# A change to a kernel

A Trainium2 kernel in Tile. Each change is traced through the code before it is run; then its result is given, and at the end why.

## The inputs

From the reference program:

~~~python
D_MODEL = 1024
BATCH = 1
SEQ = 512
DEPTH = 1
DEC_BATCH = 1
DEC_SEQ = 64
PAST_LEN = 1024
CHUNK = 64
D_MIX = D_MODEL
N_HEADS = 8
HEAD_DIM = 64
ATTN_DIM = N_HEADS * HEAD_DIM
IDX_HEADS = 8
IDX_DIM = 64
TOPK_MAX = 256
CONV_DIM = D_MIX - ATTN_DIM
CONV_WIDTH = 31
D_FF = 4 * D_MODEL
Q_BLOCK = CHUNK
EPS = 1e-6
NEG_INF = -1e30
PROJ_SIZES = (ATTN_DIM, ATTN_DIM, ATTN_DIM, IDX_HEADS * IDX_DIM, IDX_DIM, IDX_HEADS, CONV_DIM, CONV_DIM)
PROJ_DIM = int(sum(PROJ_SIZES))
PROJ_SPLITS = tuple(int(v) for v in np.cumsum(PROJ_SIZES)[:-1])
kernel_name = "hybrid_dsa_conformer_stream_step"
_drawn_inputs = setup_inputs
def setup_inputs(seed: int = 0) -> dict:
    key = jax.random.key(seed)
    ks = jax.random.split(key, 24)
    nrm = lambda k, shape, scale: jax.random.normal(k, shape, jnp.float32) * scale
    return {
        "x_prompt": nrm(ks[0], (BATCH, SEQ, D_MODEL), 1.0),
        "x_sample": nrm(ks[1], (DEC_BATCH, DEC_SEQ, D_MODEL), 1.0),
        "c_prompt": nrm(ks[2], (BATCH, D_MODEL), 1.0),
        "c_sample": nrm(ks[3], (DEC_BATCH, D_MODEL), 1.0),
        "cache_k": nrm(ks[4], (DEPTH, DEC_BATCH, PAST_LEN, N_HEADS, HEAD_DIM), 1.0),
        "cache_v": nrm(ks[5], (DEPTH, DEC_BATCH, PAST_LEN, N_HEADS, HEAD_DIM), 1.0),
        "cache_kidx": nrm(ks[6], (DEPTH, DEC_BATCH, PAST_LEN, IDX_DIM), 1.0),
        "state_conv": nrm(ks[7], (DEPTH, DEC_BATCH, CONV_WIDTH - 1, CONV_DIM), 0.5),
        "w_ada": nrm(ks[8], (DEPTH, D_MODEL, 6 * D_MODEL), 0.5 * D_MODEL ** -0.5),
        "b_ada": nrm(ks[9], (DEPTH, 6 * D_MODEL), 0.02),
        "norm1_g": 1.0 + nrm(ks[10], (DEPTH, D_MODEL), 0.02),
        "w_in": nrm(ks[11], (DEPTH, D_MODEL, PROJ_DIM), D_MODEL ** -0.5),
        "conv_w": nrm(ks[12], (DEPTH, CONV_WIDTH, CONV_DIM), CONV_WIDTH ** -0.5),
        "conv_b": nrm(ks[13], (DEPTH, CONV_DIM), 0.02),
        "conv_ln_g": 1.0 + nrm(ks[14], (DEPTH, CONV_DIM), 0.02),
        "conv_ln_b": nrm(ks[15], (DEPTH, CONV_DIM), 0.02),
        "w_out": nrm(ks[16], (DEPTH, D_MIX, D_MODEL), D_MIX ** -0.5),
        "norm2_g": 1.0 + nrm(ks[17], (DEPTH, D_MODEL), 0.02),
        "w_ff1": nrm(ks[18], (DEPTH, D_MODEL, D_FF), D_MODEL ** -0.5),
        "w_ff2": nrm(ks[19], (DEPTH, D_FF, D_MODEL), D_FF ** -0.5),
        "final_g": 1.0 + nrm(ks[20], (D_MODEL,), 0.02),
    }
def setup_inputs(seed=0):
    import zlib
    import numpy as np
    out = dict(_drawn_inputs(seed))
    spreads = {}
    factors = {'cache_k': 3.119,
     'norm1_g': 2.803,
     'conv_b': 8.0,
     'conv_ln_g': 26.945,
     'conv_ln_b': 25.196,
     'norm2_g': 6.245,
     'final_g': 8.379}
    for name, (base, spread) in spreads.items():
        noise = np.random.default_rng([zlib.crc32(name.encode()), seed]).standard_normal(out[name].shape)
        drawn = base * np.exp(spread * noise) if base else spread * noise
        out[name] = __import__('jax').numpy.asarray(drawn.astype(out[name].dtype))
    for name, factor in factors.items():
        out[name] = (out[name] * factor).astype(out[name].dtype)
    return out
~~~

## The kernel

This version passes the check below. Parts that the changes do not touch are left out, as marked.

~~~python
from contextlib import ExitStack
import concourse.bass as bass
import concourse.tile as tile
from concourse import mybir
from concourse._compat import with_exitstack
FT = mybir.dt.float32
FR = mybir.dt.float32r
BF = mybir.dt.bfloat16
I32 = mybir.dt.int32
AF = mybir.ActivationFunctionType
OP = mybir.AluOpType
AX = mybir.AxisListType
D = 1024
NK = 8
SEQ, SAMP = 512, 64
TOK = SEQ + SAMP
HALF = TOK // 2
JS = (slice(0, HALF), slice(HALF, TOK))
LS = (slice(0, 320), slice(320, TOK))
LT = ((0, 128), (128, 128), (256, 64), (320, 128), (448, 128))
SEGS = (((0, HALF, 0),), ((0, SEQ - HALF, 0), (SEQ - HALF, HALF, 1)))
PAST = 1024
KEYS = PAST + SAMP
KH = KEYS // 2
CH = ((0, 512), (512, 1024), (1024, KEYS))
NKEY = (128, 256, 384, 512)
TOPS = 256
FF = 4096
NP_ = 4
KP = FF // 128 // NP_
W = 31
ADA = 10
VEC, PEC = (0, 3), (1, 2)
P = dict(PRW=30, TPE=5, CS0=43, KYW=5, TAP=2, T0=20, IDX=2, TKS=12, ATT=4, SMP=6, MOD=21, CPW=15, MODL=6, S0=4, KEYW=5, TAPW=8, SCW=14, MODW=20, QIW=6, CSW=16, TKW=9, TK2=2, TKP=2, ATW=6, SMW=6, TT=3, CN1=8, CN2=21, CN3=8, RT=3, CNW=17)
HALO = W - 1
UW = HALO + SEQ + HALO + SAMP
CW = UW - HALO
CT = CW // 3
RW = CT + 28
EPS = 1e-6
NEG = -1e30
SENT = -3e38
FMAX = 3.4028234663852886e38
BIG = 1e33
SLOPES = [2.0 ** -(h + 1) for h in range(8)]
C_Q, C_K, C_V, C_QI, C_KI, C_GA, C_GB = 0, 512, 1024, 1536, 2048, 2120, 2632
WI_SCALE = 0.3535533845424652 * 0.125
SH1, SC1, G1, SH2, SC2, G2 = range(6)
R_B, R_G1, R_G2, R_CB, R_LG, R_LB, R_N = 0, 48, 56, 64, 68, 72, 76
A, B, S = slice(0, 64), slice(64, 128), slice(SEQ, TOK)
def f(ap):
    return ap.bitcast(FT)
def pump(g, n):
    for _ in range(n):
        next(g, None)
def chain(*gs):
    for g in gs:
        yield from g
@with_exitstack
def step_kernel(ctx: ExitStack, tc: tile.TileContext, io):
    nc = tc.nc
    act, dve, pool, pe = nc.scalar, nc.vector, nc.gpsimd, nc.tensor
    def new_pool(stack, name, bufs=1):
        return stack.enter_context(tc.tile_pool(name=name, bufs=bufs, reuse_waits="tile"))
    cst = new_pool(ctx, "cst")
    wgt = new_pool(ctx, "wgt", 2)
    med = new_pool(ctx, "med", 8)
    sml = new_pool(ctx, "sml", 8)
    big = new_pool(ctx, "big", 13)
    ps = ctx.enter_context(tc.tile_pool(name="ps", bufs=1, space=bass.MemoryType.PSUM))
    def mt(shape, dt, name, tag="m", bufs=2):
        return med.tile(shape, dt, name=name, tag=tag, bufs=bufs)
    def bank(tag, bufs):
        return ps.tile([128, 512], FT, name="ps_" + tag, tag=tag, bufs=bufs)
    def p_acc():
        return bank("acc", 3)
    def p_lg():
        return bank("lg", 2)
    def p_tp():
        return bank("tp", 2)
    def p_av():
        return bank("av", 1)
    def copy_to(eng, out, in_, scale=None):
        if eng is act:
            act.activation(out, in_, AF.Copy, scale=1.0 if scale is None else scale)
        elif eng is pool:
            pool.tensor_scalar(out, in_, 1.0, 1.0, op0=OP.mult, op1=OP.mult)
        elif scale is None:
            eng.tensor_copy(out, in_)
        else:
            eng.tensor_scalar(out, in_, scale, None, op0=OP.mult)
    def sub(eng, out, a, b):
        eng.tensor_tensor(out, a, b, op=OP.subtract)
    x_p, x_s = io["x_prompt"][0], io["x_sample"][0]
    w_ada, w_in, w_out = io["w_ada"][0], io["w_in"][0], io["w_out"][0]
    w_ff1, w_ff2 = io["w_ff1"][0], io["w_ff2"][0]
    def xtile(i):
        return (x_p[128 * i:128 * i + 128], 128) if i < 4 else (x_s, SAMP)
    start = ExitStack()
    stp = new_pool(start, "start")
    rows = stp.tile([128, 128], FT, name="rows")
    crow = stp.tile([16, 128], FT, name="crow")
    for s, ap in enumerate((io["c_prompt"], io["c_sample"])):
        nc.sync.dma_start(crow[8 * s:8 * s + 8, :], ap.rearrange("o (n c) -> (o n) c", c=128))
    parts = [(R_B, io["b_ada"]), (R_G1, io["norm1_g"]),
             (R_G2, io["norm2_g"]), (R_CB, io["conv_b"]), (R_LG, io["conv_ln_g"]), (R_LB, io["conv_ln_b"])]
    xt = []
    for i in range(5):
        src, n = xtile(i)
        t = stp.tile([128, D], FT, name=f"xtok{i}")
        nc.sync.dma_start(t[:n], src)
        xt.append((t, n))
        for r, ap in parts[2 * i:2 * i + 2]:
            k = ap.shape[1] // 128
            nc.sync.dma_start(rows[r:r + k, :], ap.rearrange("o (n c) -> (o n) c", c=128))
    BLOCKS = ((0, 2), (2, 2), (4, 2), (6, 1), (7, 1))
    def load_block(b):
        f0, nf = BLOCKS[b]
        tiles = []
        for v in range(2):
            for kh in range(2):
                t = stp.tile([128, 4, 256], FT, name="ada", tag="ada", bufs=ADA)[:, :, :128 * nf]
                c0 = 1024 * v + 128 * f0
                nc.sync.dma_start(t, w_ada[512 * kh:512 * kh + 512, c0:c0 + 128 * nf].rearrange("(k p) c -> p k c", p=128))
                tiles.append(t)
        return tiles
    wraw = {}
    def load_w(name, src, r0, c0, n=128):
        raw = wgt.tile([128, NK, 128], FT, name="wraw", tag="wraw", bufs=3)
        nc.sync.dma_start(raw[:, :, :n], src[r0:r0 + 1024, c0:c0 + n].rearrange("(k p) c -> p k c", p=128))
        wraw[name] = (raw, n)
    def split_w(name, hi=None, lo=None, eng=pool):
        raw, n = wraw.pop(name)
        if hi is None:
            hi = wgt.tile([128, NK, 128], FR, name="whi", tag="whi", bufs=2)
            lo = wgt.tile([128, NK, 128], FR, name="wlo", tag="wlo", bufs=2)
        copy_to(act, hi[:, :, :n], raw[:, :, :n])
        sub(eng, lo[:, :, :n], raw[:, :, :n], f(hi[:, :, :n]))
        return hi, lo, n
    small = stp.tile([128, 2, 512], FT, name="small")
    pool.memset(small[:, 0], 0.0)
    pool.memset(small[:64, 1], 0.0)
    ada = [load_block(0)]
    load_w("ki", w_in, 0, C_KI, 72)
    for s in range(4):
        n = 8 if s < 3 else 7
        nc.sync.dma_start(small[32 * s:32 * s + n, 0], io["conv_w"][0][s:s + 4 * n - 3:4])
    nc.sync.dma_start(small[:W, 1], io["conv_w"][0])
    nc.sync.dma_start(small[32:32 + HALO, 1], io["state_conv"][0, 0])
    load_w("gb0", w_in, 0, C_GB)
    ada.append(load_block(1))
    load_w("ga0", w_in, 0, C_GA)
    for b in (2, 3, 4):
        ada.append(load_block(b))
    begin = ExitStack()
    begin.enter_context(tc.manual_schedule(engines={mybir.EngineType.PE, mybir.EngineType.Activation, mybir.EngineType.DVE}))
    ident = cst.tile([128, 128], FT, name="ident")
    par = cst.tile([128, 128], FT, name="par")
    ones = cst.tile([128, 128], FT, name="ones")
    onec = cst.tile([128, 128], FT, name="onec")
    eps = cst.tile([128, 1], FT, name="eps")
    jp = stp.tile([128, 128], FT, name="jp")
    pool.iota(jp, pattern=[[1, 128]], base=0, channel_multiplier=-1, allow_small_or_imprecise_dtypes=True)
    dve.tensor_scalar(ident, jp, 0.0, None, op0=OP.is_equal)
    pa = mt([128, 128], FT, "pa")
    dve.tensor_scalar(pa, jp, 64.0, None, op0=OP.is_equal)
    dve.tensor_scalar(par, jp, -64.0, None, op0=OP.is_equal)
    dve.tensor_tensor(par, par, pa, op=OP.add)
    dve.tensor_tensor(par, par, ident, op=OP.add)
    pool.memset(ones, 1.0)
    pool.memset(onec, 1.0 / 512.0)
    pool.memset(eps, EPS)
    cs = cst.tile([128, NK, 32], FT, name="cs")
    pool.memset(cs, 0.0)
    cols = cst.tile([128, 128], FT, name="cols")
    def columns():
        t = p_tp()
        pe.transpose(t[:, :16], crow, ident[:16, :16])
        for s in range(2):
            act.activation(cs[:, :, s], t[:, 8 * s:8 * s + 8], AF.Silu)
        t = p_tp()
        pe.transpose(t[:, :R_N], rows[:R_N, :], ident[:R_N, :R_N])
        copy_to(dve, cols[:, :R_N], t[:, :R_N])
    mod = cst.tile([128, 6, 2, 8], FT, name="mod")
    sel = cst.tile([128, 2, 2], FT, name="sel")
    iv = ident.rearrange("p (v h x) -> p v h x", h=2, x=32)
    dve.tensor_tensor(sel, iv[:, :, 0, 0:2], iv[:, :, 1, 0:2], op=OP.add)
    def mod_steps(g, f0, nf, operand):
        w = 128 * nf
        t = p_tp()
        for kk in range(4):
            for v in range(2):
                for kh in range(2):
                    r = 32 * (2 * v + kh)
                    pe.matmul(t[r:r + 32, :w], lhsT=cs[:, 4 * kh + kk, :], rhs=operand(v, kh, kk),
                              start=kk == 0, stop=kk == 3, tile_position=(0, r))
        m = mt([128, 512], FT, "modrow", "mr", 1)
        copy_to(act, m[:, :w], t[:, :w])
        yield P["MODL"]
        t = p_tp()
        for c in range(nf):
            pe.matmul(t[:, 4 * c:4 * c + 4], lhsT=m[:, 128 * c:128 * c + 128], rhs=sel, start=True, stop=True)
        r = slice(f0, f0 + nf)
        src = t[:, :4 * nf].rearrange("p (c v s) -> p v s c", v=2, s=2)
        def both(c0):
            return cols[:, None, c0:c0 + nf].to_broadcast([128, 2, nf])
# ... lines 207 to 211 left out
    ssq = cst.tile([128, 8], FT, name="ssq")
    hat = stp.tile([128, NK, TOK], FT, name="hat")
    def rms(i):
        t, n = xt[i]
        junk = mt([128, D], BF, "junk")
        r = ssq[:n, i:i + 1]
        act.activation(junk[:n], t[:n], AF.Square, accum_out=r)
        act.activation(r, r, AF.Sqrt, bias=eps[:n], scale=1.0 / D)
        dve.reciprocal(r, r)
        dve.tensor_scalar(t[:n], t[:n], r, None, op0=OP.mult)
    def turn_in(i):
        t, n = xt[i]
        for b in range(2):
            p = p_lg() if b else p_acc()
            for c in range(4):
                k = 4 * b + c
                pe.transpose(p[:, n * c:n * c + n], t[:n, 128 * k:128 * k + 128], ident[:n, :n])
            copy_to(act if b else dve, hat[:, 4 * b:4 * b + 4, 128 * i:128 * i + n],
                    p[:, :4 * n].rearrange("p (k c) -> p k c", k=4))
    hT = []
    def modulate(k):
        h = big.tile([128, 2, TOK], FR, name="h", tag="b")
        full = mt([128, TOK], FT, "hfull")
        for s, r in ((0, slice(0, SEQ)), (1, S)):
            a, b = mod[:, SC1, s, k:k + 1], mod[:, SH1, s, k:k + 1]
            act.activation(h[:, 0, r], hat[:, k, r], AF.Identity, scale=a, bias=b)
            dve.tensor_scalar(full[:, r], hat[:, k, r], a, b, op0=OP.mult, op1=OP.add)
        sub(dve, h[:, 1, :], full, f(h[:, 0, :]))
        hT.append(h)
    def mm3(out, w, src, cs_, first, last):
        hi, lo = w
        pe.matmul(out, lhsT=hi, rhs=src[:, 0, cs_], start=first, stop=False)
        pe.matmul(out, lhsT=hi, rhs=src[:, 1, cs_], start=False, stop=False)
        pe.matmul(out, lhsT=lo, rhs=src[:, 0, cs_], start=False, stop=last)
    behind = [None]
    raws, ready, side, flags = [], [], [], set()
    def w_cols(c0):
        return w_in[:, c0:c0 + 128].rearrange("(k p) c -> p k c", p=128)
    def w_rows(hf, mm):
        return w_out[512 * hf:512 * hf + 512, 256 * mm:256 * mm + 256].rearrange("(k p) c -> p k c", p=128)
    def f_rows(src, r0, c0):
        return src[r0:r0 + 1024, c0:c0 + 128].rearrange("(k p) c -> p k c", p=128)
# ... lines 254 to 263 left out
    def fetch():
        if order:
            raw = wgt.tile([128, 1024], FT, name="wraw", tag="wraw", bufs=3)
            src = order.pop(0)
            nc.sync.dma_start(raw.rearrange("p (k c) -> p k c", k=src.shape[1]), src)
            raws.append(raw)
    def split():
        if raws:
            raw = raws.pop(0)
            hi, lo = stay.pop(0)() if len(stay) > len(raws) + len(order) else [
                wgt.tile([128, 1024], FR, name=nm, tag=nm, bufs=2) for nm in ("whi", "wlo")]
            for c in (slice(0, 512), slice(512, 1024)):
                copy_to(act, hi[:, c], raw[:, c])
                behind[0] = pool.tensor_tensor(lo[:, c], raw[:, c], f(hi[:, c]), op=OP.subtract).ins
            ready.append((hi, lo))
    def take():
        fetch()
        w = ready.pop(0)
        split()
        return w
    def spawn(g, wait=1):
        side.append([wait, g])
    def tick():
        for e in list(side):
            e[0] -= 1
            if e[0] <= 0:
                try:
                    e[0] = next(e[1]) or 1
                except StopIteration:
                    side.remove(e)
    def until(cond):
        while not cond():
            tick()
    def mtile(evac):
        hi, lo = take()
        for j in range(2):
            t = p_acc()
            for k in range(NK):
                c = slice(128 * k, 128 * k + 128)
                mm3(t[:, :HALF], (hi[:, c], lo[:, c]), hT[k], JS[j], k == 0, k == NK - 1)
                tick()
            evac(j, t[:, :HALF], JS[j])
    def evac_stack(dst, scale):
        def go(j, p, cs_):
            copy_to(act, dst[A, 0, cs_], p[A], scale)
            copy_to(act, dst[B, 1, cs_], p[B], scale)
            for o, s, hi in ((dst[B, 0, cs_], A, dst[A, 0, cs_]), (dst[A, 1, cs_], B, dst[B, 1, cs_])):
                if scale is None:
                    sub(dve, o, p[s], f(hi))
                else:
                    dve.scalar_tensor_tensor(o, p[s], scale, f(hi), op0=OP.mult, op1=OP.subtract)
        return go
    kiw = mt([128, TOK], FT, "kiw")
    kip = big.tile([128, 2, TOK], FR, name="kip", tag="b")
    def evac_ki(j, p, cs_):
        copy_to(dve, kiw[:72, cs_], p[:72])
        copy_to(act, kip[A, 0, cs_], p[A])
        copy_to(act, kip[B, 0, cs_], p[A])
        sub(dve, kip[A, 1, cs_], p[A], f(kip[A, 0, cs_]))
        sub(dve, kip[B, 1, cs_], p[A], f(kip[A, 0, cs_]))
    banks = []
    fw = {}
    def first_w(m, eng):
        hl = [stp.tile([128, NK, 128], FR, name=f"fw{m}{z}") for z in range(2)]
        fw[m] = split_w(("ki", "gb0", "ga0")[m], *hl, eng=eng)
    def front(b):
        f0, nf = BLOCKS[b]
        g = mod_steps(0, f0, nf, lambda v, kh, kk: ada[b][2 * v + kh][:, kk, :])
        next(g)
        yield
        pump(g, 1)
        for k in range(f0, f0 + nf):
            modulate(k)
            yield
    def products(k, *ms):
        h = hT[k]
        for i in ((0, 1), (2,)):
            for m in ms:
                hi, lo, n = fw[m]
                for j in range(2):
                    t = banks[2 * m + j][:n, :HALF]
                    for z in i:
                        w, x = ((hi, 0), (lo, 0), (hi, 1))[z]
                        pe.matmul(t, lhsT=w[:, k, :n], rhs=h[:, x, JS[j]], start=k + z == 0, stop=k == NK - 1 and z == 2)
    cw = cst.tile([128, 4, W], FT, name="cw")
    us = cst.tile([128, 4, 32], FT, name="us")
    wcol = cst.tile([128, 128], FT, name="wcol")
    i4 = cst.tile([128, 32], FT, name="i4")
    def conv_setup():
        t = p_tp()
        for c in range(4):
            pe.transpose(t[:, 64 * c:64 * c + 64], small[:64, 1, 128 * c:128 * c + 128], ident[:64, :64])
        tv = t[:, :256].rearrange("p (c j) -> p c j", c=4)
        t = p_lg()
        for b in range(16):
            for s in range(4):
                pe.matmul(t[32 * s:32 * s + 32, 8 * b:8 * b + 8], lhsT=small[:, 0, 32 * b:32 * b + 32],
                          rhs=ident[:, 32 * s:32 * s + 8], start=True, stop=True, tile_position=(0, 32 * s), skip_group_check=True)
        yield
        copy_to(act, cw, tv[:, :, :W])
        copy_to(act, us[:, :, :HALO], tv[:, :, 32:32 + HALO])
        copy_to(act, wcol, t[:, :128])
        dve.tensor_tensor(i4, ident[:, 0:32], ident[:, 32:64], op=OP.add)
        dve.tensor_tensor(i4, i4, ident[:, 64:96], op=OP.add)
        dve.tensor_tensor(i4, i4, ident[:, 96:128], op=OP.add)
    fr = [front(b) for b in range(5)]
    act.activation(ssq[:, 7:8], eps, AF.Sqrt)
    rms(0)
    rms(1)
    for i in range(5):
        if i < 3:
            rms(i + 2)
        if i == 3:
            columns()
        turn_in(i)
    def step(*todo):
        if not banks:
            banks.extend([p_acc(), p_acc(), p_acc(), p_lg(), p_lg(), p_av()])
        for e in todo:
            if isinstance(e, int):
                next(fr[e])
            else:
                products(*e)
    next(fr[0])
    first_w(0, pool)
    next(fr[0])
    setup = conv_setup()
    next(setup)
    first_w(1, pool)
    step((0, 0), 0)
    next(setup, None)
    step((1, 0), (0, 1))
    first_w(2, dve)
    step(1, (1, 1), 1, 1, (0, 2), (1, 2), (2, 0, 1, 2), (3, 0))
    step(2, (3, 1), 2, 3, 2, (3, 2), 3, (4, 0, 1, 2))
    fetch()
    fetch()
    ckr = big.tile([128, 8, 2, 64], FT, name="ckr", tag="b")
    for s in range(2):
        nc.sync.dma_start(ckr[:, :, s, :], io["cache_kidx"][0, 0].rearrange("(n p) d -> p n d", p=128))
    step(4, (5, 0), 4)
    split()
    step((5, 1), (5, 2), (6, 0), (7, 0))
    for j in range(2):
        evac_ki(j, banks[j][:, :HALF], JS[j])
    step((6, 1), (7, 1), (6, 2), (7, 2))
    begin.close()
    start.close()
    mid = ExitStack()
    mdp = new_pool(mid, "mid")
    drm = mid.enter_context(tc.tile_pool(name="drm", bufs=1, space=bass.MemoryType.DRAM))
    def dt_(shape, dt, name):
        return mdp.tile(shape, dt, name=name, tag="d", bufs=7)
    def conv_pe(c):
        wd = dt_([128, 32, 32], FT, "wd")
        pool.tensor_tensor(wd, i4[:, None, :].to_broadcast([128, 32, 32]),
                           wcol[:, 32 * c:32 * c + 32, None].to_broadcast([128, 32, 32]), op=OP.mult)
        ud = drm.tile([128, UW + 4], FT, name="ud", tag="ud", bufs=2)
        nc.sync.dma_start(ud, u[c])
        uv = ud.rearrange("(g p) x -> p g x", p=32)
        rps = []
        for h in range(3):
            rps.append(dt_([128, 4, RW], FT, "rep"))
            for s in range(4):
                nc.sync.dma_start(rps[h][32 * s:32 * s + 32], uv[:, :, CT * h + s:CT * h + s + RW])
        yield P["CPW"]
        for h in range(3):
            t = p_av()
            for g in range(8):
                for cg in range(4):
                    pe.matmul(t[32 * cg:32 * cg + 32, :CT], lhsT=wd[:, 8 * cg + g, :], rhs=rps[h][:, cg, 4 * g:4 * g + CT],
                              start=g == 0, stop=g == 7, tile_position=(0, 32 * cg), skip_group_check=True)
                yield
            act.activation(yc[c][:, CT * h:CT * h + CT], t[:, :CT], AF.Identity, bias=cols[:, R_CB + c:R_CB + c + 1])
# ... lines 438 to 440 left out
    yc = [mdp.tile([128, CW], FT, name=f"yc{c}") for c in range(4)]
    def glu_evac(c):
        u[c] = mdp.tile([128, UW + 4], FT, name="u", tag="u", bufs=4)
        with tc.issue_after(behind[0]):
            pool.memset(u[c][:, :HALO], 0.0)
            pool.memset(u[c][:, UW:], 0.0)
            copy_to(pool, u[c][:, HALO + SEQ:HALO + SEQ + HALO], us[:, c, :HALO])
        sig = mt([128, TOK], FT, "sig", "m", 2)
        def evac_gb(j, p, cs_):
            act.activation(sig[:, cs_], p, AF.Sigmoid)
        def evac_ga(j, p, cs_):
            for a, b, s in SEGS[j]:
                o = HALO + HALF * j + a + HALO * s
                dve.tensor_tensor(u[c][:, o:o + b - a], p[:, a:b], sig[:, HALF * j + a:HALF * j + b], op=OP.mult)
        return evac_gb, evac_ga
    def conv_state(c):
        t = p_tp()
        for s, o in enumerate((SEQ, SEQ + HALO + SAMP)):
            pe.transpose(t[:HALO, 128 * s:128 * s + 128], u[c][:, o:o + HALO], ident)
        m = mt([128, 2, 128], FT, "cso")
        copy_to(act, m[:HALO], t[:HALO, :256].rearrange("p (s x) -> p s x", s=2))
        for s, nm in enumerate(("conv_prompt", "conv_sample")):
            nc.sync.dma_start(io[nm][0, 0][:, 128 * c:128 * c + 128], m[:HALO, s])
        yield
    def glu(c):
        evac_gb, evac_ga = glu_evac(c)
        mtile(evac_gb)
        mtile(evac_ga)
        spawn(conv_state(c), P["CSW"])
        flags.add(("glu", c))
    def conv_taps(c):
        for j in range(W):
            src, w = u[c][:, j:j + CW], cw[:, c, j:j + 1]
            if j == 0:
                dve.tensor_scalar(yc[c], src, w, cols[:, R_CB + c:R_CB + c + 1], op0=OP.mult, op1=OP.add)
            else:
                dve.scalar_tensor_tensor(yc[c], src, w, yc[c], op0=OP.mult, op1=OP.add)
            yield
# ... lines 479 to 482 left out
    qi = [big.tile([128, 2, TOK], FR, name="qi", tag="b") for _ in range(4)]
    diag = mdp.tile([128, 12, 128], FR, name="diag")
    kiwt = mdp.tile([128, 5, 72], FT, name="kiwt")
    wsc = mdp.tile([128, 4, 8], FT, name="wsc")
    wss = mdp.tile([128, 4], FT, name="wss")
    kic = [dt_([128, 1024], FR, "kic") for _ in range(2)]
    score = [None] + [mdp.tile([128, 512], FT, name="score", tag="pT", bufs=4)[:, :NKEY[i]] for i in (1, 2, 3)]
    dm = [mdp.tile([128, NKEY[i]], FR, name=f"dm{i}") for i in range(4)]
    def keys():
        t = p_tp()
        for i in range(5):
            n = 128 if i < 4 else SAMP
            pe.transpose(t[:n, 72 * i:72 * i + 72], kiw[:72, 128 * i:128 * i + n], ident[:72, :72])
        copy_to(act, kiwt[:, :4, :], t[:, :288].rearrange("p (i c) -> p i c", c=72))
        copy_to(act, kiwt[:SAMP, 4, :], t[:SAMP, 288:360])
        nc.sync.dma_start(io["kidx_prompt"][0, 0].rearrange("(i p) d -> p i d", p=128), kiwt[:, :4, :64])
        nc.sync.dma_start(io["kidx_sample"][0, 0], kiwt[:SAMP, 4, :64])
        dve.tensor_scalar(wsc, kiwt[:, :4, 64:72], WI_SCALE, None, op0=OP.mult)
        wv = kiwt[:SAMP, 4, 64:72].rearrange("p (a s) -> p a s", s=2)
# ... lines 502 to 504 left out
        for b in range(2):
            t = p_tp()
            for c in range(4):
                pe.transpose(t[:, 128 * c:128 * c + 128], ckr[:, 4 * b + c].rearrange("p a d -> p (a d)"), ident)
            r = slice(512 * b, 512 * b + 512)
            copy_to(act, kic[0][:, r], t)
# ... lines 511 to 514 left out
    def bump():
        qdone[0] += 1
        yield
    def scores():
        qis = dt_([128, 4, 2, SAMP], FR, "qis")
        sacc = dt_([128, KEYS], FT, "sacc")
        sful.append(big.tile([128, KH], FT, name="sful", tag="b"))
        def prompt(h):
            for i in (1, 2, 3):
                n = NKEY[i]
                t = p_lg()
                lhs = qi[h // 2][:, h % 2, 128 * i:128 * i + 128]
                pe.matmul(t[:, :n], lhsT=lhs, rhs=kip[:, 0, :n], start=True, stop=False)
                pe.matmul(t[:, :n], lhsT=lhs, rhs=kip[:, 1, :n], start=False, stop=True)
                r = mt([128, 512], FT, "relu")
                act.activation(r[:, :n], t[:, :n], AF.Relu)
                if h == 0:
# ... lines 532 to 537 left out
        def sample(p):
            r = dt_([128, KEYS], FT, "srelu")
            lhs = qis[:, p].rearrange("p s t -> p (s t)")
            for c, (a, b) in enumerate(CH):
                t = p_lg() if c < 2 else p_tp()
                for q in range(2):
                    rhs = kip[:, q, S] if c == 2 else kic[q][:, a:b]
# ... lines 545 to 551 left out
        def total():
            for a, b, bank_ in ((0, 512, p_lg), (512, KH, p_tp)):
                t = bank_()
                for s in range(2):
                    pe.matmul(t[64 * s:64 * s + 64, :b - a], lhsT=par[:, :64], rhs=sacc[:, KH * s + a:KH * s + b], start=True,
                              stop=True, tile_position=(0, 64 * s), skip_group_check=True)
                copy_to(act, sful[0][:, a:b], t[:, :b - a])
                yield 2
            spawn(topk_sample(sful[0]), 1)
# ... lines 561 to 573 left out
    def distance(i):
        n = NKEY[i]
        d = mdp.tile([128, 512], FT, name="dist", tag="pr", bufs=2)[:, :n]
        with tc.issue_after(behind[0]):
            pool.iota(d, pattern=[[-1, n]], base=128 * i, channel_multiplier=1, allow_small_or_imprecise_dtypes=True)
        act.activation(d, d, AF.Abs)
        return d
    last = [None]
    def topk_prompt():
        def steps(*ts):
            m8 = [sml.tile([128, 8], FT, name="m8", tag="m8") for _ in ts]
            for m, i in zip(m8, ts):
                dve.max(m, score[i])
            for m, i in zip(m8, ts):
                last[0] = dve.match_replace(score[i], m, score[i], SENT).ins
        def penalty(i):
            n = NKEY[i]
            pen = mt([128, 512], FT, "pen")
            dve.tensor_scalar(pen[:, :n], score[i], SENT, BIG, op0=OP.not_equal, op1=OP.mult)
            last[0] = dve.tensor_tensor(dm[i], pen[:, :n], distance(i), op=OP.add).ins
            flags.add(("dm", i))
# ... lines 595 to 604 left out
    bits = mdp.tile([128, 16, 3], I32, name="bits")
    low = [29, 27, 25, 24] + list(range(22, -1, -2))
    dms = []
    def topk_sample(sful):
        sg = mdp.tile([128, 24], FT, name="sg")
# ... lines 610 to 613 left out
        dms.append(big.tile([128, KEYS], FR, name="dms", tag="b"))
        gc = mdp.tile([128, 2, KH], BF, name="gc", tag="sp", bufs=1)
        eq, cum = gc[:, 0], gc[:, 1].bitcast(mybir.dt.int16)
        def swap(dst, src):
            for o, i in ((A, B), (B, A)):
                dve.tensor_scalar(dst[o], src[i], -1.0, None, op0=OP.mult)
        def count(thr, op):
            dve.tensor_scalar(cum, sful, thr, 0.0, op0=op, op1=OP.add, accum_out=cnt)
            swap(oth, cnt)
            sub(dve, cnt, cnt, oth)
# ... lines 624 to 647 left out
        count(th, OP.is_gt)
        dve.tensor_scalar(eq, sful, th, None, op0=OP.is_equal)
        dve.tensor_scalar(cnt, cnt, -1.0, float(TOPS), op0=OP.mult, op1=OP.add)
        yield
# ... lines 652 to 657 left out
        for s, r in enumerate((A, B)):
            pool.iota(cum[r], pattern=[[-1, KH]], base=PAST - KH * s, channel_multiplier=1)
        dve.tensor_scalar(sful, eq, 0.0, BIG, op0=OP.is_equal, op1=OP.mult)
        act.activation(cum, cum, AF.Abs)
        dve.tensor_tensor(sful, sful, cum, op=OP.add)
# ... lines 663 to 668 left out
    qbd = mdp.tile([128, 4, 2, 128], FR, name="qbd")
    ksn = mdp.tile([128, 4, 2, SAMP], FR, name="ksn")
    vsn = mdp.tile([SAMP, 512], FT, name="vsn")
    st = {}
    def qkv(p):
# ... lines 674 to 676 left out
        def evac_q(j, t, cs_):
            n = HALF if j == 0 else SEQ - HALF
            r = slice(HALF * j, HALF * j + n)
            for s, (own, oth) in enumerate(((A, B), (B, A))):
                copy_to(act, qd[s][own, 0, r], t[own, :n], 0.125)
                copy_to(act, qd[s][oth, 0, r], t[own, :n], 0.125)
                dve.scalar_tensor_tensor(qd[s][own, 1, r], t[own, :n], 0.125, f(qd[s][own, 0, r]), op0=OP.mult, op1=OP.subtract)
                copy_to(act, qd[s][oth, 1, r], f(qd[s][own, 1, r]))
                if j:
                    o = qbd[own, p, :, 64 * s:64 * s + 64]
                    copy_to(act, o[:, 0], t[own, n:HALF], 0.125)
                    dve.scalar_tensor_tensor(o[:, 1], t[own, n:HALF], 0.125, f(o[:, 0]), op0=OP.mult, op1=OP.subtract)
        def evac_k(j, t, cs_):
            n = HALF if j == 0 else SEQ - HALF
            r = slice(HALF * j, HALF * j + n)
            copy_to(act, kst[A, 0, r], t[A, :n])
            copy_to(act, kst[B, 1, r], t[B, :n])
            sub(dve, kst[B, 0, r], t[A, :n], f(kst[A, 0, r]))
            sub(dve, kst[A, 1, r], t[B, :n], f(kst[B, 1, r]))
            if j:
                copy_to(act, ksn[:, p, 0], t[:, n:HALF])
                sub(dve, ksn[:, p, 1], t[:, n:HALF], f(ksn[:, p, 0]))
            copy_to(act, kv[:, 0, cs_], t)
        def evac_v(j, t, cs_):
            copy_to(act, kv[:, 1, cs_], t)
        def tokens(z):
            t = p_tp()
            for i in range(4):
                pe.transpose(t[:, 128 * i:128 * i + 128], kv[:, z, 128 * i:128 * i + 128], ident)
            m = mdp.tile([128, 4, 128], FT, name="kvtok", tag="kv", bufs=2) if z else mt([128, 4, 128], FT, "ktok")
            copy_to(act, m.rearrange("p i c -> p (i c)"), t)
            nm = ("k", "v")[z]
            nc.sync.dma_start(io[nm + "_prompt"][0, 0].rearrange("(i p) h d -> p i (h d)", p=128)[:, :, pc], m)
            if z:
                vtok.append(m)
            yield 2
            t = p_tp()
            pe.transpose(t[:SAMP, :128], kv[:, z, S], ident)
            o = vsn[:, pc] if z else mt([SAMP, 128], FT, "kvs")
            copy_to(act, o, t[:SAMP, :128])
            nc.sync.dma_start(io[nm + "_sample"][0, 0].rearrange("t h d -> t (h d)")[:, pc], o)
            if z == 0:
                st[p] = (qd, kst, vtok[0])
# ... lines 720 to 729 left out
    def attn_prompt(p):
# ... lines 731 to 734 left out
        mixT[p] = big.tile([128, 2, TOK], FR, name="mix", tag="b")
        units = [(i, s) for i in range(4) for s in range(2)]
        prob, probT = {}, {}
        def logits(x):
            i, s = units[x]
            n = NKEY[i]
            t = p_lg()
            for z in range(2):
                pe.matmul(t[:, :n], lhsT=qd[s][:, z, 128 * i:128 * i + 128], rhs=kst[:, s, :n], start=z == 0, stop=False)
            pe.matmul(t[:, :n], lhsT=diag[:, 2 * p + s, :], rhs=dm[i], start=False, stop=True)
            prob[x] = pt = mdp.tile([128, 512], FT, name="prob", tag="pr", bufs=2)
            m = sml.tile([128, 4], FT, name="mx", tag="mx")
            dve.tensor_reduce(m[:, 0:1], t[:, :n], axis=AX.X, op=OP.max, negate=True)
            act.activation(pt[:, :n], t[:, :n], AF.Exp, bias=m[:, 0:1], accum_out=m[:, 1:2])
            dve.reciprocal(m[:, 1:2], m[:, 1:2])
            pool.tensor_scalar(pt[:, :n], pt[:, :n], m[:, 1:2], 1.0, op0=OP.mult, op1=OP.mult)
        def turn(x):
            i, s = units[x]
            pt, t = prob.pop(x), p_tp()
            for c in range(i + 1):
                pe.transpose(t[:, 128 * c:128 * c + 128], pt[:, 128 * c:128 * c + 128], ident)
            probT[x] = mdp.tile([128, 512], FT, name="probT", tag="pT", bufs=4)
            copy_to(act, probT[x][:, :NKEY[i]], t[:, :NKEY[i]])
        def values(i):
            av = p_av()
            pts = [probT.pop(2 * i + s) for s in range(2)]
            for c in range(i + 1):
                for s in range(2):
                    pe.matmul(av[64 * s:64 * s + 64, :128], lhsT=vt[:, c, 64 * s:64 * s + 64],
                              rhs=pts[s][:, 128 * c:128 * c + 128], start=c == 0, stop=c == i, tile_position=(0, 64 * s),
                              skip_group_check=True)
            r = slice(128 * i, 128 * i + 128)
            copy_to(act, mixT[p][:, 0, r], av[:, :128])
            sub(dve, mixT[p][:, 1, r], av[:, :128], f(mixT[p][:, 0, r]))
# ... lines 769 to 779 left out
    def attn_sample(p):
        def load(nm, c):
            t = mdp.tile([128, 4, 128], FT, name="ct", tag="ct", bufs=2)
            src = io[nm][0, 0].rearrange("(i p) h d -> p i (h d)", p=128)
            nc.sync.dma_start(t, src[:, 4 * c:4 * c + 4, 128 * p:128 * p + 128])
            return t
        ck = [load("cache_k", c) for c in range(2)]
# ... lines 787 to 789 left out
        pt = mdp.tile([128, KEYS], FT, name="sprob", tag="sp", bufs=1)
        m = sml.tile([128, 8], FT, name="mx", tag="mx")
        kk = {2: ksn[:, p]}
        def kturn(c):
            t = p_tp()
            for i in range(4):
                pe.transpose(t[:, 128 * i:128 * i + 128], ck[c][:, i], ident)
            kk[c] = mdp.tile([128, 2, 512], FR, name="kT", tag="kT", bufs=1)
            copy_to(act, kk[c][:, 0], t)
            sub(dve, kk[c][:, 1], t, f(kk[c][:, 0]))
        def logits(c):
            a, b = CH[c]
            n = b - a
            t = p_lg()
            k = kk.pop(c)
            for x, (ql, kl) in enumerate(((0, 0), (0, 1), (1, 0))):
                pe.matmul(t[:, :n], lhsT=qbd[:, p, ql], rhs=k[:, kl], start=x == 0, stop=False)
            pe.matmul(t[:, :n], lhsT=diag[:, 8 + p, :], rhs=dms[0][:, a:b], start=False, stop=True)
            copy_to(act, pt[:, a:b], t[:, :n])
            dve.tensor_reduce(m[:, c:c + 1], t[:, :n], axis=AX.X, op=OP.max)
# ... lines 810 to 816 left out
        logits(2)
        dve.tensor_reduce(m[:, 3:4], m[:, :3], axis=AX.X, op=OP.max, negate=True)
        act.activation(pt, pt, AF.Exp, bias=m[:, 3:4], accum_out=m[:, 4:5])
        dve.reciprocal(m[:, 4:5], m[:, 4:5])
# ... lines 821 to 823 left out
        for b, (a, e) in enumerate(CH):
            t = p_tp()
            n = min(128, e - a)
            w = (e - a) // n
            for c in range(w):
                pe.transpose(t[:n, 128 * c:128 * c + 128], pt[:, a + n * c:a + n * c + n], ident)
            pT = mdp.tile([128, 512], FT, name="sprobT", tag="pT", bufs=4)
            copy_to(act if b else dve, pT[:n, :128 * w], t[:n, :128 * w])
# ... lines 832 to 834 left out
        for b, (pT, n, w) in enumerate(pTs):
            for c in range(w):
                for s in range(2):
                    lhs = cv[b][:, c, 64 * s:64 * s + 64] if b < 2 else vsn[:, 128 * p + 64 * s:128 * p + 64 * s + 64]
                    pe.matmul(av[64 * s:64 * s + 64, :64], lhsT=lhs, rhs=pT[:n, 128 * c + 64 * s:128 * c + 64 * s + 64],
                              start=b + c == 0, stop=b == 2, tile_position=(0, 64 * s), skip_group_check=True)
        copy_to(act, mixT[p][:, 0, S], av[:, :64])
        sub(dve, mixT[p][:, 1, S], av[:, :64], f(mixT[p][:, 0, S]))
        flags.add(("sample", p))
        yield
    def mod_rest():
        def load(g, fb):
            tl = []
            for v in range(2):
                t = mdp.tile([128, NK, 128], FT, name="ada2", tag="ada2", bufs=2)
                c0 = 2048 * g + 1024 * v + 128 * fb
                nc.sync.dma_start(t, w_ada[:, c0:c0 + 128].rearrange("(k p) c -> p k c", p=128))
                tl.append(t)
            return tl
# ... lines 854 to 862 left out
    def spread(acc, scale, dst, dg):
        t = p_tp()
        pe.matmul(t[:, 0:5], lhsT=ones, rhs=ones[:, 0:5], start=True, stop=True)
        for i in range(5):
            n = 128 if i < 4 else SAMP
            pe.matmul(t[:n, i:i + 1], lhsT=acc[:, 128 * i:128 * i + n], rhs=ones[:, 0:1], start=True, stop=True)
        r = sml.tile([128, 8], FT, name="rs", tag="rs", bufs=2)[:, :5]
        act.activation(r, t[:, :5], AF.Sqrt, bias=eps, scale=scale)
        dve.reciprocal(r, r)
        dgv = dg.rearrange("p (i c) -> p i c", i=5)
        dve.tensor_tensor(dgv, ident[:, None, :].to_broadcast([128, 5, 128]), r[:, :, None].to_broadcast([128, 5, 128]), op=OP.mult)
        yield P["CN3"]
        ta, tb = p_tp(), p_tp()
        pe.matmul(ta, lhsT=ones, rhs=dg[:, :SEQ], start=True, stop=True)
        pe.matmul(tb[:, :SAMP], lhsT=ones, rhs=dg[:, SEQ:TOK], start=True, stop=True)
        copy_to(act, dst[:, :SEQ], ta)
        copy_to(act, dst[:, S], tb[:, :SAMP])
        yield
    mixC = []
    def conv_norm():
        while "taps" not in flags:
            yield
        sm = mdp.tile([128, UW + 4], FT, name="csum", tag="u", bufs=4)
# ... lines 886 to 889 left out
        YR = ((0, SEQ, 0), (SEQ, TOK, SEQ + HALO))
        mean = [p_lg(), p_lg()]
        for (a, b, o), t in zip(YR, mean):
            pe.matmul(t[:, :b - a], lhsT=onec, rhs=sm[:, o:o + b - a], start=True, stop=True)
        s2 = mdp.tile([128, UW + 4], FT, name="csq", tag="u", bufs=4)
        for c in range(4):
# ... lines 896 to 908 left out
    def mix_conv():
        for c in range(4):
            m = big.tile([128, 2, TOK], FR, name="mixc", tag="b")
            copy_to(act, m[:, 0], yc[c][:, :TOK])
            sub(dve, m[:, 1], yc[c][:, :TOK], f(m[:, 0]))
            mixC.append(m)
    x1 = []
    def residual_in():
        for _ in range(4):
            x1.append(big.tile([128, 2, TOK], FT, name="x1", tag="b"))
        todo = [(b, i) for b in range(2) for i in range(5)]
        xs = []
        def load():
            if todo:
                b, i = todo.pop(0)
                src, n = xtile(i)
                t = dt_([128, 512], FT, "xre")
                nc.sync.dma_start(t[:n], src[:, 512 * b:512 * b + 512])
                xs.append((t, n))
        load()
        load()
        for b in range(2):
            for i in range(5):
                t, n = xs.pop(0)
                q = p_tp()
                for c in range(4):
                    pe.transpose(q[:, n * c:n * c + n], t[:n, 128 * c:128 * c + 128], ident[:n, :n])
                for kk in range(2):
                    copy_to(act if kk else dve, x1[2 * b + kk][:, :, 128 * i:128 * i + n],
# ... lines 938 to 941 left out
    def residual(t, r, m, g):
        xm = x1[m // 2][:, m % 2]
        for s, a, b in ((0, r.start, min(r.stop, SEQ)), (1, max(r.start, SEQ), r.stop)):
            if a < b:
                dve.scalar_tensor_tensor(xm[:, a:b], t[:, a - r.start:b - r.start], mod[:, g, s, m:m + 1], xm[:, a:b],
                                         op0=OP.mult, op1=OP.add)
# ... lines 948 to 965 left out
    def prepare():
# ... lines 967 to 974 left out
        for h in range(8):
            pool.tensor_scalar(diag[:, h, :], ident, -SLOPES[h], 1.0, op0=OP.mult, op1=OP.mult)
        yield 4
        for p in range(4):
            for s in range(2):
                r = slice(64 * s, 64 * s + 64)
                pool.tensor_scalar(diag[r, 8 + p, :], ident[r], -SLOPES[2 * p + s], 1.0, op0=OP.mult, op1=OP.mult)
        yield
    def samples():
        for p in range(4):
            yield from attn_sample(p)
    def convs_pe():
        for c in PEC:
            while "scores" not in flags or ("glu", c) not in flags:
                yield
            yield 8
            yield from conv_pe(c)
    def convs():
        taps = [conv_taps(c) for c in range(4)]
        yield P["S0"]
        for _ in range(P["T0"]):
# ... lines 996 to 1004 left out
        flags.add("taps")
    with tc.manual_schedule(engines={mybir.EngineType.PE}):
        spawn(prepare(), P["PRW"])
        spawn(keys(), P["KEYW"])
# ... lines 1009 to 1030 left out
    mid.close()
    late = ctx.enter_context(ExitStack())
    ffp = new_pool(late, "ff")
    def ft_(shape, dt, name):
        return ffp.tile(shape, dt, name=name, tag="d", bufs=21)
    mlp = ExitStack()
    mlp.enter_context(tc.manual_schedule(engines={mybir.EngineType.PE, mybir.EngineType.Activation, mybir.EngineType.DVE,
                                                  mybir.EngineType.Pool}))
    act.activation(ssq[:, 7:8], eps, AF.Sqrt)
    s2 = ft_([128, TOK], FT, "s2x")
    h2 = [ft_([128, 2, TOK + 2], FR, "h2") for _ in range(NK)]
# ... lines 1042 to 1046 left out
    def settle():
        while owed:
            owed.pop(0)()
    def norm2(m, j):
        xm, h, r = x1[m // 2][:, m % 2], h2[m], JS[j]
        settle()
        q = p_tp()[:, :HALF]
        segs = [(slice(HALF * j + o, HALF * j + e), mod[:, SC2, s, m:m + 1]) for o, e, s in SEGS[j]]
        for c, a in segs:
            act.activation(h[:, 0, c], xm[:, c], AF.Copy, scale=a)
        act.activation(q, xm[:, r], AF.Square)
        def rest():
            for c, a in segs:
                dve.scalar_tensor_tensor(h[:, 1, c], xm[:, c], a, f(h[:, 0, c]), op0=OP.mult, op1=OP.subtract)
            if m == 0:
                copy_to(dve, s2[:, r], q)
            else:
                dve.tensor_tensor(s2[:, r], q, s2[:, r], op=OP.add)
# ... lines 1065 to 1070 left out
    def p_ff():
        turns[0] += 1
        return (p_av, p_lg, p_lg, p_acc, p_acc, p_acc)[turns[0] % 6]()
    def weight():
        return [w.rearrange("p (k c) -> p k c", k=NK) for w in take()]
    def group(t, w, src, r, ks):
        for k in ks:
            mm3(t, (w[0][:, k], w[1][:, k]), src[k], r, k == 0, k == NK - 1)
    FRONT, LAST = range(NK - 1), range(NK - 1, NK)
    JX = (slice(0, HALF), slice(HALF, TOK + 2))
    def ff1(ts, parts=(range(NK),)):
        w = weight()
        for ks in parts:
            for j in (1, 0):
                if j not in ts:
                    ts[j] = p_ff()[:, :HALF + 2 * j]
                group(ts[j], w, h2, JX[j], ks)
            yield
    def ff1_evac(ts):
        a = ft_([128, 2, TOK], FR, "a")
        z = mt([128, TOK], FT, "z")
        bs = sml.tile([128, 2], FT, name="bs", tag="bs")
        copy_to(dve, bs, ts[1][:, HALF:HALF + 2])
        def half(j):
            r, q = JS[j], ts[j][:, :HALF]
            dve.tensor_tensor(z[:, r], q, rbc[:, r], op=OP.mult)
            settle()
            for o, e, s in SEGS[j]:
                y = z[:, HALF * j + o:HALF * j + e]
                act.activation(y, y, AF.Relu, bias=bs[:, s:s + 1])
            act.activation(q, z[:, r], AF.Square)
            def rest():
                copy_to(dve, a[:, 0, r], q)
                sub(dve, a[:, 1, r], q, f(a[:, 0, r]))
            owed.append(rest)
# ... lines 1106 to 1126 left out
    def second_layer(ws, ms, a_, rs):
        gs = [(m, r, p_ff()[:, :r.stop - r.start]) for m in ms for r in rs]
        for m, r, t in gs:
            group(t, ws[m], a_, r, FRONT)
        for m, r, t in gs:
            group(t, ws[m], a_, r, LAST)
            residual(t, r, m, G2)
# ... lines 1134 to 1144 left out
    def kept(m):
        if m < 4:
            return [big.tile([128, 1024], FR, name="wl", tag="b") for _ in range(2)]
        return [ft_([128, 1024], FR, "wl") for _ in range(2)]
    stay += [lambda m=m: kept(m) for m in range(NK)]
    a_ = first_layer(NP_ - 1)
    fg = ft_([128, D], FT, "fg")
    g = io["final_g"]
    nc.sync.dma_start(fg, bass.AP(tensor=g.tensor, offset=g.offset, ap=[[0, 128], [1, D]]))
    fs = cst.tile([128, 5, 8], FT, name="fs")
    def final(i, o, n, ks, y, p):
        t = p()
        w = 128 * len(ks)
        for c, k in enumerate(ks):
            pe.transpose(t[:n, 128 * c:128 * c + 128], x1[k // 2][:, k % 2, o:o + n], ident)
        r = slice(128 * ks[0], 128 * ks[0] + w)
        dve.tensor_tensor(y[:n, r], t[:n, :w], fg[:n, r], op=OP.mult)
        junk = mt([128, 512], FT, "junk2")
        act.activation(junk[:n, :w], t[:n, :w], AF.Square, accum_out=fs[:n, i, ks[0] // 2:ks[0] // 2 + 1])
# ... lines 1164 to 1186 left out
    ys = [big.tile([128, D], FT, name="y", tag="b") for _ in range(2)]
# ... lines 1188 to 1203 left out
_INS = ["x_prompt", "x_sample", "c_prompt", "c_sample", "cache_k", "cache_v", "cache_kidx", "state_conv", "w_ada",
        "b_ada", "norm1_g", "w_in", "conv_w", "conv_b", "conv_ln_g", "conv_ln_b", "w_out", "norm2_g", "w_ff1",
        "w_ff2", "final_g"]
_OUTS = [("y_prompt", (1, 512, 1024)), ("y_sample", (1, 64, 1024)), ("k_prompt", (1, 1, 512, 8, 64)),
# ... lines 1208 to 1210 left out
def kernel(**inputs):
# ... lines 1212 to 1215 left out
    arrays, io = {}, {}
    for name in _INS:
# ... lines 1218 to 1221 left out
        io[name] = nc.dram_tensor(name, a.shape, mybir.dt.from_np(a.dtype), kind="ExternalInput").ap()
    for name, shape in _OUTS:
        io[name] = nc.dram_tensor(name, shape, FT, kind="ExternalOutput").ap()
# ... lines 1225 to 1229 left out
~~~

## The check

Each version is built for the chip and then run in the instruction-level simulator with its race detector on. The run must end, and the outputs must be finite and agree with the reference within bounds. A version can fail by a data race, a semaphore race, a deadlock, NaN or inf, wrong values, a read of memory that it has not written, or a refusal by the build. The simulator fills memory that was never written with NaN and refuses most reads of bytes that still belong to an earlier tile. Tile gives a tile its slot at its first write; tiles of one tag take their slots in the order in which the code first writes them, while other ready work may be reordered; a deadlock over slots is found when the kernel is built.

## Change 1, to the kernel above

~~~diff
--- before.py
+++ after.py
@@ -29,7 +29,7 @@
 NP_ = 4
 KP = FF // 128 // NP_
 W = 31
-ADA = 10
+ADA = 15
 VEC, PEC = (0, 3), (1, 2)
 P = dict(PRW=30, TPE=5, CS0=43, KYW=5, TAP=2, T0=20, IDX=2, TKS=12, ATT=4, SMP=6, MOD=21, CPW=15, MODL=6, S0=4, KEYW=5, TAPW=8, SCW=14, MODW=20, QIW=6, CSW=16, TKW=9, TK2=2, TKP=2, ATW=6, SMW=6, TT=3, CN1=8, CN2=21, CN3=8, RT=3, CNW=17)
 HALO = W - 1
@@ -98,6 +98,25 @@
         return (x_p[128 * i:128 * i + 128], 128) if i < 4 else (x_s, SAMP)
     start = ExitStack()
     stp = new_pool(start, "start")
+    begin = ExitStack()
+    begin.enter_context(tc.manual_schedule(engines={mybir.EngineType.PE, mybir.EngineType.Activation, mybir.EngineType.DVE,
+                                                     mybir.EngineType.Pool}))
+    ident = cst.tile([128, 128], FT, name="ident")
+    par = cst.tile([128, 128], FT, name="par")
+    ones = cst.tile([128, 128], FT, name="ones")
+    onec = cst.tile([128, 128], FT, name="onec")
+    eps = cst.tile([128, 1], FT, name="eps")
+    jp = stp.tile([128, 128], FT, name="jp")
+    pool.iota(jp, pattern=[[1, 128]], base=0, channel_multiplier=-1, allow_small_or_imprecise_dtypes=True)
+    dve.tensor_scalar(ident, jp, 0.0, None, op0=OP.is_equal)
+    pa = mt([128, 128], FT, "pa")
+    dve.tensor_scalar(pa, jp, 64.0, None, op0=OP.is_equal)
+    dve.tensor_scalar(par, jp, -64.0, None, op0=OP.is_equal)
+    dve.tensor_tensor(par, par, pa, op=OP.add)
+    dve.tensor_tensor(par, par, ident, op=OP.add)
+    pool.memset(ones, 1.0)
+    pool.memset(onec, 1.0 / 512.0)
+    pool.memset(eps, EPS)
     rows = stp.tile([128, 128], FT, name="rows")
     crow = stp.tile([16, 128], FT, name="crow")
     for s, ap in enumerate((io["c_prompt"], io["c_sample"])):
@@ -107,12 +126,12 @@
     xt = []
     for i in range(5):
         src, n = xtile(i)
-        t = stp.tile([128, D], FT, name=f"xtok{i}")
+        t = stp.tile([128, D], FT, name=f"xtok{i}", tag="ada", bufs=ADA)
         nc.sync.dma_start(t[:n], src)
         xt.append((t, n))
         for r, ap in parts[2 * i:2 * i + 2]:
             k = ap.shape[1] // 128
-            nc.sync.dma_start(rows[r:r + k, :], ap.rearrange("o (n c) -> (o n) c", c=128))
+            pool.dma_start(rows[r:r + k, :], ap.rearrange("o (n c) -> (o n) c", c=128))
     BLOCKS = ((0, 2), (2, 2), (4, 2), (6, 1), (7, 1))
     def load_block(b):
         f0, nf = BLOCKS[b]
@@ -138,40 +157,22 @@
         sub(eng, lo[:, :, :n], raw[:, :, :n], f(hi[:, :, :n]))
         return hi, lo, n
     small = stp.tile([128, 2, 512], FT, name="small")
-    pool.memset(small[:, 0], 0.0)
-    pool.memset(small[:64, 1], 0.0)
     ada = [load_block(0)]
     load_w("ki", w_in, 0, C_KI, 72)
-    for s in range(4):
-        n = 8 if s < 3 else 7
-        nc.sync.dma_start(small[32 * s:32 * s + n, 0], io["conv_w"][0][s:s + 4 * n - 3:4])
-    nc.sync.dma_start(small[:W, 1], io["conv_w"][0])
-    nc.sync.dma_start(small[32:32 + HALO, 1], io["state_conv"][0, 0])
     load_w("gb0", w_in, 0, C_GB)
     ada.append(load_block(1))
     load_w("ga0", w_in, 0, C_GA)
     for b in (2, 3, 4):
         ada.append(load_block(b))
-    begin = ExitStack()
-    begin.enter_context(tc.manual_schedule(engines={mybir.EngineType.PE, mybir.EngineType.Activation, mybir.EngineType.DVE}))
-    ident = cst.tile([128, 128], FT, name="ident")
-    par = cst.tile([128, 128], FT, name="par")
-    ones = cst.tile([128, 128], FT, name="ones")
-    onec = cst.tile([128, 128], FT, name="onec")
-    eps = cst.tile([128, 1], FT, name="eps")
-    jp = stp.tile([128, 128], FT, name="jp")
-    pool.iota(jp, pattern=[[1, 128]], base=0, channel_multiplier=-1, allow_small_or_imprecise_dtypes=True)
-    dve.tensor_scalar(ident, jp, 0.0, None, op0=OP.is_equal)
-    pa = mt([128, 128], FT, "pa")
-    dve.tensor_scalar(pa, jp, 64.0, None, op0=OP.is_equal)
-    dve.tensor_scalar(par, jp, -64.0, None, op0=OP.is_equal)
-    dve.tensor_tensor(par, par, pa, op=OP.add)
-    dve.tensor_tensor(par, par, ident, op=OP.add)
-    pool.memset(ones, 1.0)
-    pool.memset(onec, 1.0 / 512.0)
-    pool.memset(eps, EPS)
     cs = cst.tile([128, NK, 32], FT, name="cs")
     pool.memset(cs, 0.0)
+    pool.memset(small[:, 0], 0.0)
+    pool.memset(small[:64, 1], 0.0)
+    for s in range(4):
+        n = 8 if s < 3 else 7
+        pool.dma_start(small[32 * s:32 * s + n, 0], io["conv_w"][0][s:s + 4 * n - 3:4])
+    pool.dma_start(small[:W, 1], io["conv_w"][0])
+    pool.dma_start(small[32:32 + HALO, 1], io["state_conv"][0, 0])
     cols = cst.tile([128, 128], FT, name="cols")
     def columns():
         t = p_tp()
@@ -354,7 +355,7 @@
         for c in range(4):
             pe.transpose(t[:, 64 * c:64 * c + 64], small[:64, 1, 128 * c:128 * c + 128], ident[:64, :64])
         tv = t[:, :256].rearrange("p (c j) -> p c j", c=4)
-        t = p_lg()
+        t = p_tp()
         for b in range(16):
             for s in range(4):
                 pe.matmul(t[32 * s:32 * s + 32, 8 * b:8 * b + 8], lhsT=small[:, 0, 32 * b:32 * b + 32],
@@ -384,26 +385,31 @@
                 next(fr[e])
             else:
                 products(*e)
+    def warm(n):
+        t = p_tp()
+        for _ in range(n):
+            pe.matmul(t[:, :128], lhsT=ones, rhs=ones, start=True, stop=True)
+    first_w(0, dve)
     next(fr[0])
-    first_w(0, pool)
+    warm(3)
     next(fr[0])
+    warm(6)
+    first_w(1, dve)
+    step((0, 0), 0)
+    first_w(2, dve)
+    step((0, 1, 2), 1, (1, 0), 1, 1, (1, 1, 2), (2, 0, 1, 2), 2, (3, 0), 2, 2, (3, 1, 2), (4, 0), 3, (4, 1), 3, (4, 2))
     setup = conv_setup()
     next(setup)
-    first_w(1, pool)
-    step((0, 0), 0)
+    step((5, 0))
     next(setup, None)
-    step((1, 0), (0, 1))
-    first_w(2, dve)
-    step(1, (1, 1), 1, 1, (0, 2), (1, 2), (2, 0, 1, 2), (3, 0))
-    step(2, (3, 1), 2, 3, 2, (3, 2), 3, (4, 0, 1, 2))
+    step(4)
     fetch()
     fetch()
     ckr = big.tile([128, 8, 2, 64], FT, name="ckr", tag="b")
     for s in range(2):
         nc.sync.dma_start(ckr[:, :, s, :], io["cache_kidx"][0, 0].rearrange("(n p) d -> p n d", p=128))
-    step(4, (5, 0), 4)
+    step((5, 1, 2), 4, (6, 0), (7, 0))
     split()
-    step((5, 1), (5, 2), (6, 0), (7, 0))
     for j in range(2):
         evac_ki(j, banks[j][:, :HALF], JS[j])
     step((6, 1), (7, 1), (6, 2), (7, 2))
~~~

### Trace

1. Hunks, in order.
   - `ADA` goes from 10 to 15.
   - The `begin` stack, with `Pool` added to the manual engines, and the constants `ident` to `eps` move ahead of the loads.
   - `xtok{i}` joins tag `ada` with 15 bufs. The six `rows` loads go to `pool.dma_start`.
   - The two `small` memsets and its six loads move after `pool.memset(cs, 0.0)`, with the loads issued from Pool.
   - The second tile of `conv_setup` goes from `p_lg` to `p_tp`.
   - New `warm(n)` writes a `tp` bank. All `first_w` subtractions run on DVE, and the steps are reordered.

2. Space of tag `ada`. An `xtok` row is 1024 x 4 = 4096 bytes; an ada tile is 4 x 256 x 4 = 4096 bytes. Before: 5 + 10 slots of 4 KiB. After: 15 slots of 4 KiB. The total stays at 60 KiB, and a tag may hold different shapes of equal size.

3. Slots of `ada`. First writes in code order are xtok0-4, block 0 (4 tiles), block 1 (4), then blocks 2, 3 and 4 (4 each): 25 tiles in 15 slots.
   - xtok takes 5, block 0 makes 9, block 1 makes 13, and two tiles of block 2 make 15.
   - The last two of block 2 need two releases. xtok0 and xtok1 are last read by `turn_in(0)` and `turn_in(1)`, which need only their own loads, `ident` and `eps`.
   - Block 3 takes three slots from xtok2-4 and one from block 0. Block 4 takes three from block 0 and one from block 1.

   Could a blocked load hold up one that a release needs? Block 0's readers are the first `next(fr[0])`, needing `cs` and block 0. Block 1's readers are the `1` of the long step. Before it, the manual streams need raw `ki`, `gb0` and `ga0`; all three loads stand before block 2. The `ga0` load follows block 1, whose slots are free from the start. Even a strictly in-order SP queue has no cycle.

4. Raw weights. `wraw` has three slots, filled by ki, gb0 and ga0. `first_w(0, dve)`, `first_w(1, dve)` and `first_w(2, dve)` read them before either `fetch()`, so both fetches get a released slot. The subtraction reads SBUF and writes an FR tile in SBUF, legal on DVE; `fw` is filled for m = 0, 1, 2 before its first `products`.

5. Pool order under the manual schedule: iota, three memsets, six `rows` loads, the `cs` memset, two `small` memsets, six `small` loads, then the subtractions of `split()`. Does any wait on something later? The iota writes a fresh `jp`. The `small` loads overwrite memset bytes, so they need those memsets complete; queue order alone would not give that, but Tile tracks the write-after-write and emits the wait. `split()` waits for an ACT copy of a fetched raw tile, and that copy stands in ACT order after steps that need no later Pool work. No cycle. The loads are plain fp32 copies, which the Trainium skill's DMA page allows from GpSimd.

6. Who writes `rows` and `small` before they are read? `rows` gets 48 + 8 + 8 + 4 + 4 + 4 = 76 rows, exactly `rows[:R_N]`. `small[:, 0]` is fully zeroed, then 8, 8, 8 and 7 rows land. `small[:64, 1]` is zeroed, then rows 0-30 and 32-61 land. `setup = conv_setup()` now comes later still, while the `start` pool is open. `cs` is zeroed before the two Silu writes in code order, so its other columns stay zero.

7. Constants. `ident` is made from `jp` before any transpose; `eps` before `act.activation(ssq[:, 7:8], eps, AF.Sqrt)`. `pa` is still the first printed tile of tag `m`. Nothing in the moved block reads `rows` or `cs`.

8. Generator counts. A two-tile block takes three `next` calls: matmuls, first `modulate`, second `modulate`. A one-tile block takes two.
   - fr[0]: two direct calls and the `0` give h0 and h1.
   - The long step holds three 1s (h2, h3), three 2s (h4, h5) and two 3s (h6).
   - Block 4: `step(4)`, then the 4 after `(5, 1, 2)`, gives h7.

   Reads: (1,0) follows h1; (2,...) and (3,0) follow h3; (3,1,2) and (4,...) follow h5; (5,0) too; (6,0) and (7,0) follow the last 4. `hT[k]` exists at each.

9. Product coverage.
   - m=0: k = 0 alone, 1 alone, 2, 3, 4, 5, 6, 7.
   - m=1: 0, 1, 2, 3, 4, 5, 6, 7.
   - m=2: the same.

   Each pair occurs once, k=0 first and k=7 last, so `start=k + z == 0` opens each group and `stop` closes it. `evac_ki` reads banks 0 and 1 after (7,0).

10. PSUM. `banks` takes three acc, two lg and one av: all six non-tp banks are held by the time `conv_setup` runs. A later `p_lg()` in `conv_setup` could have no slot; the changed line now asks for `p_tp()`. Both tp slots are then open across the yield: is a third wanted meanwhile? `step((5, 0))` uses only `banks`. Then `next(setup, None)` emits the ACT copies of `tv` and `t[:, :128]`, and only after that does `step(4)` ask for tp. Front(3)'s bank users stand earlier in PE, ACT and DVE order. The slots close.

11. Contents of the second setup tile: 16 x 8 = 128 columns on four 32-partition strips, all written before the copy of `[:, :128]`. The transposes of `tv` lie in another bank, so a `start` there cannot clear these bits.

12. `warm`: a tp tile gets 3 and later 6 matmuls of fp32 `ones`, each with `start=True`, and is never read. `ones` is written by Pool first. Does its `start` touch a live group? By the Trainium skill's PSUM page it clears written-bits only in its own bank; live tiles have other banks. At `warm(3)` the first front(0) bank awaits an ACT copy, but the second slot holds `columns()`' last tile, whose DVE copy stands earlier. At `warm(6)` an older tile's readers are all issued already. No reader is owed, so release follows the last matmul.

13. The `b` tag: eight h, `ckr` and `kip` make ten of 13 slots. `ckr` still comes before h7 and `kip` after it. `modrow` has one slot, and each front consumes its row before the next front starts.

14. The unseen tail of `mod_steps` (lines 207 to 211) is not changed and is pumped as often as before. How the builder handles a Pool-issued DMA inside a manual Pool schedule is not printed; nothing on the lines makes it illegal.

15. Weighing: the riskiest accesses are the two simultaneous tp tiles of `conv_setup`, closed by `next(setup, None)` ahead of `step(4)`, and the reuse of xtok slots, closed by `turn_in` standing before every block-2 use. No fault follows from the printed lines; the forecast is a pass, with residual doubt about the manual Pool stream.

Verdict before the run: it passes the check (chance of passing: 87 in 100).

### Result

The version passed the check. It also gave the right result on a Trainium2 chip.

## Why change 1 passed

A near version deadlocked:

~~~text
DeadlockException: Deadlock detected!
Tile wraw_868 (needed by I-869, InstDMACopy from kernel.py::269) is waiting for a slot of tag 'wraw' (without tag= or offset=, a tile's tag is its name) of pool 'wgt' (bufs=3); all of that tag's slots are held by wraw_644, wraw_646, wraw_771.
Tile ps_tp_619 (needed by I-620, InstMatmult from kernel.py::196) is waiting for a slot of tag 'tp' of pool 'ps' (bufs=2); all of that tag's slots are held by ps_tp_543, ps_tp_548.
If the tiles on a line above must be live at the same time, raise bufs= for their tag or give some of them another tag.
  line 1230, in kernel: with tile.TileContext(nc) as tc:
~~~

From that version to this one:

~~~diff
--- before.py
+++ after.py
@@ -401,6 +401,7 @@
     setup = conv_setup()
     next(setup)
-    step((5, 0), 4)
+    step((5, 0))
     next(setup, None)
+    step(4)
     fetch()
     fetch()
~~~

The place most easily broken is the `tp` tag with two slots. `banks` keeps the other six PSUM banks, so `conv_setup` takes both of its tiles from `p_tp()` and holds them across its `yield`. Their readers are the ACT copies of `cw`, `us` and `wcol`, issued only by `next(setup, None)`. Here `step((5, 0))` between them touches only `banks`, and `next(setup, None)` stands before `step(4)`, whose `mod_steps` opens with `t = p_tp()`.

In the near version `step((5, 0), 4)` stood first. Its matmul needed a third `tp` tile; the `modrow` copy on ACT waited for that matmul, and under the manual schedule the setup copies stood behind the `modrow` copy. That is a cycle. The message shows it: `ps_tp_619`, needed by `I-620, InstMatmult`, waits while `ps_tp_543` and `ps_tp_548` hold both slots; those are likely the two setup tiles. The `wraw_868` line is likely a consequence: raw tiles are released by splits whose ACT copies stand behind the blocked one.

The deciding rule, that a slot is released only after all its readers, and that when all of the tag's slots are held the readers of at least one holder must not stand behind the waiter, or behind work that waits for it, in a fixed engine order, comes from the code and the message.

The trace in hindsight. The forecast was right. Step 10 decided it: it counted both `tp` slots as open across the yield, asked whether a third is wanted meanwhile, and closed it with `next(setup, None)` ahead of `step(4)`, exactly the order the near version lacks. Recounted: 25 tiles in 15 `ada` slots, 60 KiB before and after, 76 rows, three calls for a two-tile front and two for a one-tile front. Step 14 left open lines 207 to 211 of `mod_steps` and DMAs issued from Pool under the manual Pool schedule; the build, the simulator run and the chip run settle both for this version.

To carry over. When a generator keeps PSUM tiles open across a `yield` under a manual schedule, count the tag's slots at each call placed between its halves, and check that the copies that free them come earlier in engine order than the next request for that tag.
